# A change to a kernel

A Trainium2 kernel in Tile. Each change is traced through the code before it is run; then its result is given, and at the end why.

## The inputs

From the reference program:

~~~python
D_MODEL = 1024
BATCH = 1
SEQ = 512
DEPTH = 1
CHUNK = 64
ROPE_THETA = 10000.0
RMS_EPS = 1e-6
NEG_INF = -1e30
A_HEADS = 8
A_HEAD_DIM = 64
A_WIDTH = A_HEADS * A_HEAD_DIM
IDX_HEADS = 8
IDX_DIM = 64
IDX_ROPE_DIM = 32
TOPK_MAX = 256
SPARSE_Q_BLOCK = 32
B_HEADS = 8
B_NOPE_DIM = 64
B_ROPE_DIM = 32
B_QK_DIM = B_NOPE_DIM + B_ROPE_DIM
B_V_DIM = 64
B_WIDTH = B_HEADS * B_V_DIM
Q_LORA = 384
KV_LORA = 256
DENSE_Q_BLOCK = 128
D_MIX = A_WIDTH + B_WIDTH
IN_SPLITS = (A_WIDTH, A_WIDTH, A_WIDTH, A_WIDTH, IDX_HEADS * IDX_DIM, IDX_DIM, IDX_HEADS,
             Q_LORA, KV_LORA, B_ROPE_DIM, B_WIDTH)
D_IN = 4 * A_WIDTH + IDX_HEADS * IDX_DIM + IDX_DIM + IDX_HEADS + Q_LORA + KV_LORA + B_ROPE_DIM + B_WIDTH
kernel_name = "hybrid_dsa_mla_parallel_heads"
_drawn_inputs = setup_inputs
def setup_inputs(seed: int = 0) -> dict:
    key = jax.random.key(seed)
    ks = jax.random.split(key, 12)
    f32 = jnp.float32
    def gain(k, n):
        return 1.0 + 0.02 * jax.random.normal(k, (DEPTH, n), f32)
    x = jax.random.normal(ks[0], (BATCH, SEQ, D_MODEL), f32)
    norm_gain = gain(ks[1], D_MODEL)
    w_in = jax.random.normal(ks[2], (DEPTH, D_MODEL, D_IN), f32) * D_MODEL ** -0.5
    a_q_norm = gain(ks[3], A_HEAD_DIM)
    a_k_norm = gain(ks[4], A_HEAD_DIM)
    b_q_latent_norm = gain(ks[5], Q_LORA)
    b_kv_latent_norm = gain(ks[6], KV_LORA)
    w_uq = jax.random.normal(ks[7], (DEPTH, Q_LORA, B_HEADS * B_QK_DIM), f32) * Q_LORA ** -0.5
    w_ukv = jax.random.normal(ks[8], (DEPTH, KV_LORA, B_HEADS * (B_NOPE_DIM + B_V_DIM)), f32) * KV_LORA ** -0.5
    b_q_norm = gain(ks[9], B_QK_DIM)
    b_k_norm = gain(ks[10], B_QK_DIM)
    w_out = jax.random.normal(ks[11], (DEPTH, D_MIX, D_MODEL), f32) * D_MIX ** -0.5
    return {"x": x, "norm_gain": norm_gain, "w_in": w_in, "a_q_norm": a_q_norm,
            "a_k_norm": a_k_norm, "b_q_latent_norm": b_q_latent_norm,
            "b_kv_latent_norm": b_kv_latent_norm, "w_uq": w_uq, "w_ukv": w_ukv,
            "b_q_norm": b_q_norm, "b_k_norm": b_k_norm, "w_out": w_out}
def setup_inputs(seed=0):
    import zlib
    import numpy as np
    out = dict(_drawn_inputs(seed))
    spreads = {}
    factors = {'norm_gain': 6.317,
     'a_q_norm': 8.0,
     'a_k_norm': 8.0,
     'b_q_latent_norm': 8.0,
     'b_kv_latent_norm': 8.0,
     'b_q_norm': 8.0,
     'b_k_norm': 8.0}
    for name, (base, spread) in spreads.items():
        noise = np.random.default_rng([zlib.crc32(name.encode()), seed]).standard_normal(out[name].shape)
        drawn = base * np.exp(spread * noise) if base else spread * noise
        out[name] = __import__('jax').numpy.asarray(drawn.astype(out[name].dtype))
    for name, factor in factors.items():
        out[name] = (out[name] * factor).astype(out[name].dtype)
    return out
~~~

## The kernel

This version passes the check below.

~~~python
from contextlib import ExitStack
import numpy as np
import concourse.bass as bass
import concourse.tile as tile
from concourse import mybir
from concourse._compat import with_exitstack
F32 = mybir.dt.float32
F32R = mybir.dt.float32r
AF = mybir.ActivationFunctionType
OP = mybir.AluOpType
AX = mybir.AxisListType
S = 512
D = 1024
NT = S // 128
EPS = 1e-6
NEG = -1e30
TOPK = 128
COL = {"q_a": 0, "k_a": 512, "v_a": 1024, "g_a": 1536, "q_i": 2048, "k_i": 2560,
       "c_q": 2632, "c_kv": 3016, "k_rope": 3272, "g_b": 3304}
def constants():
    pos = np.arange(S, dtype=np.float32)
    def table(d):
        half = d // 2
        freqs = np.power(10000.0, -np.arange(half) * 2.0 / d).astype(np.float32)
        ang = (pos[:, None] * freqs[None, :]).astype(np.float64)
        c, s = np.cos(ang), np.sin(ang)
        t = np.stack([np.concatenate([c, c], 1), np.concatenate([-s, s], 1)], 1)
        return t.reshape(NT, 128, 2, d).transpose(1, 2, 0, 3).reshape(128, -1).astype(np.float32)
    q = np.arange(128)
    mask = np.where((q[None, :] // 64) <= (q[:, None] // 64), 0.0, NEG).astype(np.float32)
    wide = np.concatenate([np.zeros((128, 384), np.float32), mask], 1)
    freqs = np.power(10000.0, -np.arange(16) * 2.0 / 32).astype(np.float32)
    ang = (pos[None, :] * freqs[:, None]).astype(np.float64)
    c, s = np.cos(ang), np.sin(ang)
    head = np.stack([np.concatenate([c, c, np.ones((32, S))]), np.concatenate([-s, s, np.zeros((32, S))])], 1)
    feat = np.concatenate([head, head]).reshape(128, -1).astype(np.float32)
    return np.ascontiguousarray(
        np.concatenate([table(64), table(32), np.eye(128, dtype=np.float32), wide, feat], 1))
AHEAD = 8
BANKS = {"mm": 3, "tr": 2, "sc": 2, "pv": 1}
LAG_KI = 7500
LAG_SMALL = 2500
LAG_QI = 3000
LAG_SCALE = 4200
LAG_QA = 6800
LAG_KA = 10500
KEEP_SMALL = 8
KEEP_QI = 5
KEEP_GATE = 9
KEEP_QK = 9
KEEP_LATENT = 6
KEEP_EXP = 4
KEEP_UP = 4
WARM = 11
QI_SKEW = 1.99
QI_BANK = "sc", "sc", "pv", "mm"
QI_POOL = True
TK = (2, 5, 5, 13, 12, 6)
I0, I2 = 4, 18
B0, B1, B2, B3, B4 = 9, 84, 23, 11, 7
F0 = 6
A0, A1, OA = 2, 62, 18
W_A = (3, 2, 2)
STEPS_B = [("q", 0, 3), ("t", 1, 2), ("q", 0, 2), ("v", -2, 0), ("p", -1, 0), ("q", 0, 1), ("v", -2, 1),
           ("t", 1, 1), ("q", 0, 0), ("p", -1, 1), ("t", 1, 0), ("p", -1, 2)]
STEPS_A = [("q", 0, 3), ("q", 0, 2), ("v", -2, 0), ("v", -2, 1), ("q", 0, 1), ("p", -1, 1), ("p", -1, 0),
           ("q", 0, 0), ("p", -1, 2)]
DRAIN_B = [("p", 0, 2), ("v", -1, 0), ("p", 0, 0), ("v", -1, 1), ("p", 0, 1), ("v", 0, 0), ("v", 0, 1)]
DRAIN_A = [("v", -1, 0), ("p", 0, 0), ("v", -1, 1), ("p", 0, 1), ("v", 0, 0), ("p", 0, 2), ("v", 0, 1)]
TURN_BANK = ("pv", "tr", "tr")
PT_BANK_B = ("tr", "mm", "tr")
PT_BANK_A = ("mm", "tr", "tr")
Z_POOL_B, Z_POOL_A = (1, 3), (3, 0)
@with_exitstack
def layer(ctx: ExitStack, tc: tile.TileContext, x, norm_gain, w_in, a_q_norm, a_k_norm, b_q_latent,
          b_kv_latent, w_uq, w_ukv, b_q_norm, b_k_norm, w_out, cst, out):
    nc = tc.nc
    P = ctx.enter_context(tc.tile_pool(name="sb", bufs=1))
    PS = ctx.enter_context(tc.tile_pool(name="ps", bufs=1, space=bass.MemoryType.PSUM))
    ctx.enter_context(tc.manual_schedule(engines={mybir.EngineType.PE}))
    E = lambda e: nc.gpsimd if e == "P" else nc.vector
    BUFS = {"tmp": 5, "sml": 12, "b8": 4, "qk8": 4, "V": 2, "gm": 11, "bq": 2, "pt2": 4, "pt1": 4, "wst": 3, "wh": 9,
            "wl": 9, "z0": 2, "z1": 2, "z2": 2, "z3": 2, "m8": 4}
    def sb(tag, shape, dt=F32, name=None):
        return P.tile(list(shape), dt, name=name or tag, tag=tag, bufs=BUFS[tag])
    def tmp(shape=(128, 512)):
        return sb("tmp", shape)
    def small(n):
        return sb("sml", (128, n))
    def psum(tag):
        return PS.tile([128, 512], F32, name=tag, tag=tag, bufs=BANKS[tag])
    def f32(ap):
        return ap.bitcast(F32)
    def rows(ap, n):
        return bass.AP(tensor=ap.tensor, offset=ap.offset, ap=[[0, 128], [1, n]])
    def tok(t):
        return slice(t * 128, t * 128 + 128)
    clock = [0.0]
    waiting = []
    def matmul(o, l, r, start, stop):
        nc.tensor.matmul(o, l, r, start=start, stop=stop)
        clock[0] += max(r.shape[-1], 128) * 0.417
    def transpose(o, i, idn):
        nc.tensor.transpose(o, i, idn)
        clock[0] += 107.0
    def later(ns, fn, served=False):
        waiting.append((clock[0] + ns, len(waiting), fn, served))
    def serve(served=True):
        due = [w for w in waiting if w[0] <= clock[0] and w[3] == served]
        if due:
            w = min(due, key=lambda e: e[:2])
            waiting.remove(w)
            w[2]()
        return due
    def tick():
        while serve(False):
            pass
    def settle():
        while waiting:
            w = min(waiting, key=lambda e: e[:2])
            waiting.remove(w)
            w[2]()
    def run(g):
        for _ in g:
            tick()
    def take(g, n):
        for _ in range(n):
            if next(g, None) is None:
                return
            yield 1
    def weave(*streams):
        live = [[g, n, 0] for g, n in streams]
        while live:
            s = min(live, key=lambda e: e[2] / e[1])
            if next(s[0], None) is None:
                live.remove(s)
            s[2] += 1
            tick()
    def low(g, offset):
        while True:
            with tc.high_priority(offset=-offset):
                if next(g, None) is None:
                    return
            yield 1
    def mm3(o, lh, ll, rh, rl, first, last):
        matmul(o, lh, rh, first, False)
        matmul(o, lh, rl, False, False)
        matmul(o, ll, rh, False, last)
    def mm3w(o, lh, ll, rh, rl, first, last):
        matmul(o, lh, rh, first, False)
        matmul(o, ll, rh, False, False)
        matmul(o, lh, rl, False, last)
    def mm2(o, l, rh, rl, first, last):
        matmul(o, l, rh, first, False)
        matmul(o, l, rl, False, last)
    xv = x.rearrange("(t p) d -> p t d", p=128)
    xin = [sb("qk8", (128, 2, D), name=f"xin{i}") for i in range(2)]
    ident = P.tile([128, 128], F32, name="ident")
    grow = sb("z0", (128, 128), name="grow")
    wst = sb("qk8", (128, 8, 104), name="smw")
    wv = w_in.rearrange("(k p) c -> p k c", p=128)
    SWH, SWL = sb("V", (128, 8, 104), F32R, "swh"), sb("V", (128, 8, 104), F32R, "swl")
    for t in range(NT):
        nc.sync.dma_start(xin[t // 2][:, t % 2], xv[:, t])
    nc.gpsimd.memset(ident, 1.0)
    nc.gpsimd.affine_select(ident, ident, pattern=[[-1, 128]], compare_op=OP.is_equal, fill=0.0, base=0, channel_multiplier=1)
    nhalf = P.tile([128, 8], F32, name="nhalf")
    nc.gpsimd.memset(nhalf, -0.5)
    epsc = P.tile([128, 1], F32, name="epsc")
    nc.gpsimd.memset(epsc, EPS)
    def rsqrt(dst, src):
        return nc.gpsimd.tensor_tensor(dst, src, nhalf[:, :src.shape[-1]], op=OP.pow)
    copies, subs, dsubs, used = [], [], [], [0]
    def after(v, u):
        tc.add_manual_dep(v.ins, u.ins.name, mybir.DependencyInfo(
            mybir.DependencyClass.NoSync, mybir.DependencyReason.DATA), reason="order")
    def chain(*ins):
        for v, u in zip(ins[1:], ins):
            after(v, u)
    zero = sb("pt2", (128, 512), name="zero")
    nc.vector.memset(zero, 0.0)
    warm = psum("tr")
    for _ in range(WARM):
        matmul(warm, zero[:, 0:128].bitcast(F32R), zero.bitcast(F32R), True, True)
    reach = sb("z1", (128, 256), name="reach")
    nc.scalar.dma_start(reach[0:16, 0:16], x.rearrange("(p r) d -> p r d", r=16)[16:32, 0, 0:16])
    wake = P.tile([128, 1], F32, name="wake")
    wake_ = nc.scalar.activation(wake, epsc, AF.Square)
    for d in (nc.scalar.dma_start(grow[0:8], norm_gain.rearrange("(k p) -> k p", p=128)),
              nc.scalar.dma_start(grow[8:11], b_q_latent.rearrange("(k p) -> k p", p=128)),
              nc.scalar.dma_start(grow[11:13], b_kv_latent.rearrange("(k p) -> k p", p=128))):
        after(d, wake_)
    def first(ins, m):
        for c in copies[used[0] + 1 + m:]:
            after(c, ins)
    plan, where, done = [], {}, []
    IN = {"q_a": 0, "k_a": 512, "v_a": 1024, "g_a": 1536, "q_i": 2048, "g_b": 3304}
    def weight(name, eng="P", high="A"):
        part = None
        if "/" in name:
            name, part = name.split("/")
        if name in IN:
            w, k0, k1, c, n = w_in, 0, 8, IN[name], 512
        elif name == "c_q":
            w, k0, k1, c, n = w_in, 0, 8, 2632, 384
        elif name == "c_kv":
            w, k0, k1, c, n = w_in, 0, 8, 3016, 256
        elif name[:3] == "ukv":
            w, k0, k1, c, n = w_ukv, 0, 2, 512 * int(name[3]), 512
        elif name[:2] == "uq":
            w, k0, k1, c, n = w_uq, 0, 3, 384 * int(name[2]), 384
        else:
            k0, k1 = {"ob": (4, 8), "oa": (0, 3), "oz": (3, 4)}[name[:2]]
            w, c, n = w_out, 512 * int(name[2]), 512
        ks = list(range(k0, k1))
        if part:
            a, b = part.split(":")
            ks = ks[int(a):int(b)]
        for i, k in enumerate(ks):
            where[name, k - k0] = len(plan)
            plan.append((w, k, c, n, eng[i % len(eng)], high[i % len(high)]))
    def chunk(w, k, c, n, eng, he):
        st = sb("gm" if len(done) < 8 else "wst", (128, n), name="wst")
        nc.sync.dma_start(st, w[k * 128:(k + 1) * 128, c:c + n])
        h = sb("wh", (128, n), F32R)
        l = sb("wl", (128, n), F32R)
        if he == "A":
            copies.append(nc.scalar.copy(h, st))
        else:
            copies.append(E(he).tensor_copy(h, st))
        i = E(eng).tensor_tensor(l, st, f32(h), op=OP.subtract)
        (subs if eng == "P" else dsubs).append(i)
        return h, l
    def small_weights():
        for a in range(0, 8, 4):
            ks = slice(a, a + 4)
            nc.sync.dma_start(wst[:, ks, 72:104], wv[:, ks, 3272:3304])
            nc.sync.dma_start(wst[:, ks, 0:72], wv[:, ks, 2560:2632])
    def wt(name, i, ahead=AHEAD):
        j = where[name, i]
        used[0] = max(used[0], j)
        while len(done) < min(len(plan), j + ahead):
            if len(done) == 8:
                small_weights()
            done.append(chunk(*plan[len(done)]))
        return done[j]
    weight("c_kv", "P", "PPAAAAAA")
    weight("q_i", "PPPD")
    weight("c_q", "P")
    for n in ("g_b/0:2", "ukv0", "g_b/2:3", "uq0", "g_b/3:5", "ukv1", "g_b/5:6", "uq1", "g_b/6:8"):
        weight(n, "P")
    for n in ("g_a", "q_a", "k_a", "v_a", "ob0", "ob1", "oa0", "oa1", "oz0", "oz1"):
        weight(n, *{'oa1': ('PPPD', 'AD'), 'oz1': ('PPPD',)}.get(n, "P"))
    def tok_jobs(name, nk, lh, ll, n, tiles, use, c=0, mm3=mm3):
        def job(t):
            def step(a, k):
                h, l = wt(name, k)
                mm3(a[:, :n], lh(k)[:, tok(t)], ll(k)[:, tok(t)], h[:, c:c + n], l[:, c:c + n], k == 0, k == nk - 1)
            return nk, step, lambda a: use(t, a)
        return [job(t) for t in tiles]
    def feat_jobs(name, nk, rh, rl, tiles, use):
        def job(c, m):
            def step(a, k):
                h, l = name(k) if callable(name) else wt(name, k)
                mm3(a[:m], h[:, c:c + m], l[:, c:c + m], rh(k), rl(k), k == 0, k == nk - 1)
            return nk, step, lambda a: use((c, m), a)
        return [job(c, m) for c, m in tiles]
    def stream(jobs, group=2, banks=("mm",), skew=True):
        order, start = [], 0
        for i, (nk, _, _) in enumerate(jobs):
            s = start if skew else start - start % nk
            order += [(s + k, i, k) for k in range(nk)]
            start += nk / group if skew in (True, False) else skew
        acc = {}
        for _, i, k in sorted(order):
            nk, step, use = jobs[i]
            if k == 0:
                acc[i] = psum(banks[i % len(banks)])
            step(acc[i], k)
            if k == nk - 1:
                use(acc.pop(i))
            yield 1
    gains = P.tile([128, 13], F32, name="gains")
    XH = [sb("b8", (128, 4, S), F32R, f"xh{i}") for i in range(2)]
    XL = [sb("b8", (128, 4, S), F32R, f"xl{i}") for i in range(2)]
    def xh(k):
        return XH[k // 4][:, k % 4]
    def xl(k):
        return XL[k // 4][:, k % 4]
    SQ, TTR, POW, SCL = {}, {}, {}, {}
    for t in range(NT):
        xt = xin[t // 2][:, t % 2]
        r = small(4)
        sq = tmp(), tmp()
        SQ[t] = nc.scalar.activation(sq[0], xt[:, 0:512], AF.Square, scale=D ** -0.5, accum_out=r[:, 0:1])
        TTR[t] = nc.vector.tensor_tensor_reduce(sq[1], xt[:, 512:], xt[:, 512:], 1.0 / D, EPS, OP.mult, OP.add, r[:, 1:2])
        POW[t] = nc.gpsimd.tensor_tensor(r[:, 2:3], r[:, 0:1], r[:, 1:2], op=OP.add), rsqrt(r[:, 3:4], r[:, 2:3])
        SCL[t] = []
        for xs in (xt[:, 0:512], xt[:, 512:]) if t in (0, 2) else (xt,):
            e = nc.gpsimd if t == 9 else nc.vector
            if t == 9:
                SCL[t].append(e.tensor_scalar(xs, xs, r[:, 3:4], 0.0, op0=OP.mult, op1=OP.add))
            else:
                SCL[t].append(e.tensor_scalar(xs, xs, r[:, 3:4], None, op0=OP.mult))
    xb, XA, XD = {}, {}, {}
    XB = ("mm", "mm", "mm", "pv"), ("sc", "sc", "mm", "mm")
    def x_turn(t, ks=range(8)):
        hf = t // 2
        for k in ks:
            c = (k // 4) * 256 + (t % 2) * 128
            if c == 0:
                xb[hf, k % 4] = psum(XB[hf][k % 4])
            transpose(xb[hf, k % 4][:, c:c + 128], xin[hf][:, t % 2, k * 128:k * 128 + 128], ident)
    def x_split(hf):
        for k in range(8):
                p, h, l = [xb[hf, k % 4][:, (k // 4) * 256:(k // 4) * 256 + 256]] + [
                    f(k)[:, hf * 256:hf * 256 + 256] for f in (xh, xl)]
                XA[hf, k] = nc.scalar.activation(h, p, AF.Copy, scale=gains[:, k:k + 1])
                XD[hf, k] = nc.vector.scalar_tensor_tensor(l, p, gains[:, k:k + 1], f32(h), op0=OP.mult, op1=OP.subtract)
    cs32 = P.tile([128, 2, NT, 32], F32, name="cs32")
    wide = P.tile([128, 512], F32, name="wide")
    gb = P.tile([128, 2, 96], F32, name="gb")
    ga = P.tile([128, 2, 64], F32, name="ga")
    def table(dst, raw, g, d):
        h = d // 2
        after(nc.gpsimd.tensor_tensor(dst[:, 0], raw[:, 0], g[:, None, :].to_broadcast([128, NT, d]), op=OP.mult), SINE[-1])
        for a, b in ((0, h), (h, 0)):
            after(nc.gpsimd.tensor_tensor(dst[:, 1, :, a:a + h], raw[:, 1, :, a:a + h],
                                          g[:, None, b:b + h].to_broadcast([128, NT, h]), op=OP.mult), SINE[-1])
    TB = [P.tile([128, 2, NT, 32], F32, name=f"tb{i}") for i in range(2)]
    TA = [P.tile([128, 2, NT, 64], F32, name=f"ta{i}") for i in range(2)]
    gcol = P.tile([128, 3], F32, name="gcol")
    def tables():
        raw = tmp((128, 2, NT, 64))
        nc.sync.dma_start(raw, cst[:, 0:512])
        for i in range(2):
            table(TB[i], cs32, gb[:, i, 64:96], 32)
        nc.gpsimd.memset(gcol[:, 0:1], 1.0)
        nc.gpsimd.tensor_tensor(gcol[0:64, 0:1], gcol[0:64, 1:2], gcol[0:64, 2:3], op=OP.mult)
        for i in range(2):
            table(TA[i], raw, ga[:, i], 64)
    def halves(ap):
        return ap.rearrange("p h (s d) -> p h s d", s=2)
    def rope_mul(m1, m2, src, tab, t, heads, d):
        h = d // 2
        nc.vector.tensor_tensor(
            halves(m2), halves(src)[:, :, ::-1, :],
            tab[:, 1, t].rearrange("p (s d) -> p s d", s=2)[:, None].to_broadcast([128, heads, 2, h]), op=OP.mult)
        nc.vector.tensor_tensor(m1, src, tab[:, 0, t][:, None, :].to_broadcast([128, heads, d]), op=OP.mult)
    def split(h, l, p):
        return nc.scalar.copy(h, p), nc.vector.tensor_tensor(l, p, f32(h), op=OP.subtract)
    sm = P.tile([128, NT, 40], F32, name="sm")
    HALF = slice(0, 64), slice(64, 128)
    KIH = sb("z3", (128, S), F32R, "kih")
    KIL = sb("z3", (128, S), F32R, "kil")
    QSUM, SINE = [], []
    def use_small(_, a):
        st, m = tmp(), tmp()
        first(nc.scalar.copy(st[64:104], a[64:104]), KEEP_SMALL)
        w = sb("bq", (64, S))
        nc.vector.stream_shuffle(w, a[0:64], [(i + 16) % 32 for i in range(32)])
        nc.vector.tensor_tensor(a[0:64], a[0:64], turns[0][0:64], op=OP.mult)
        nc.gpsimd.tensor_tensor(w, w, turns[1][0:64], op=OP.mult)
        nc.vector.tensor_tensor(a[0:64], a[0:64], w, op=OP.add)
        for u in range(2):
            nc.scalar.copy(KIH[HALF[u]], a[0:64])
        for u in range(2):
            kil = nc.vector.tensor_tensor(KIL[HALF[u]], a[0:64], f32(KIH[0:64]), op=OP.subtract)
        def turn():
            p = psum("tr")
            for t in range(NT):
                transpose(p[:, t * 40:t * 40 + 40], st[64:104, tok(t)], ident[64:104, 64:104])
            p3 = p[:, :160].rearrange("p (t c) -> p t c", t=NT)
            nc.scalar.copy(sm, p3)
            nc.scalar.activation(sm[:, :, 0:8], sm[:, :, 0:8], AF.Copy, scale=512 ** -0.5)
        later(LAG_SMALL, turn)
    dve = [None]
    cq, ckv, cqs, ckvs = [], [], [], []
    def latent(a, gcol, hl, sqs, tag):
        h = sb(tag, (128, S), F32R, "lath")
        l = sb(tag, (128, S), F32R, "latl")
        sq = tmp()
        g = gains[:, gcol + len(hl):gcol + len(hl) + 1]
        e = nc.scalar.activation(h, a, AF.Copy, scale=g)
        first(e, KEEP_LATENT)
        after(nc.scalar.activation(sq, a, AF.Square), e)
        dve[0] = nc.vector.scalar_tensor_tensor(l, a, g, f32(h), op0=OP.mult, op1=OP.subtract).ins
        if sqs:
            nc.gpsimd.tensor_tensor(sqs[0], sqs[0], sq, op=OP.add)
        else:
            sqs.append(sq)
        hl.append((h, l))
    def lat_q(_, a):
        latent(a, 8, cq, cqs, "gm")
    def lat_kv(_, a):
        latent(a, 11, ckv, ckvs, "pt2")
    def qi_jobs():
        def job(g):
            def step(a, k):
                h, l = wt("q_i", k)
                mm3(a[:, :384], h[:, tok(g)], l[:, tok(g)], xh(k)[:, 128:], xl(k)[:, 128:], k == 0, k == 7)
            return 8, step, lambda a: use_qi(g, a)
        return [job(g) for g in range(4)]
    x_turn(0)
    gp = psum("sc")
    transpose(gp[:, :13], grow[:13], ident[:13, :13])
    gains_ = nc.scalar.copy(gains, gp[:, :13])
    x_turn(1, (0, 4, 1, 5, 2, 6, 3, 7))
    x_split(0)
    kv_acc = [psum("tr") for _ in range(2)]
    def kv_step(hf, j, k):
        c, m = slice(hf * 256, hf * 256 + 256), slice(j * 128, j * 128 + 128)
        h, l = wt("c_kv", k, 9 if hf else 9 - k)
        mm3(kv_acc[j][:, c], h[:, m], l[:, m], xh(k)[:, c], xl(k)[:, c], hf == 0 and k == 0, hf == 1 and k == 7)
    for e in "T20145 00 10 01 11 02 12 03 13 T22637 04 14 05 15 06 T301234567 16 07 17".split():
        if e[0] == "T":
            x_turn(int(e[1]), map(int, e[2:]))
        else:
            kv_step(0, int(e[0]), int(e[1]))
    x_split(1)
    SWA, SWD = [], []
    for a in range(0, 8, 4):
        ks = slice(a, a + 4)
        SWA.append(nc.scalar.copy(SWH[:, ks], wst[:, ks]))
    for a in range(0, 8, 4):
        ks = slice(a, a + 4)
        SWD.append(nc.vector.tensor_tensor(SWL[:, ks], wst[:, ks], f32(SWH[:, ks]), op=OP.subtract))
    xa, xd = [[f[hf, k] for hf in range(2) for k in range(8)] for f in (XA, XD)]
    chain(wake_, SQ[0], SQ[1], SQ[2], gains_, xa[0], xa[1], xa[2], xa[3], copies[2], xa[4], copies[3], xa[5], SQ[3], xa[6], copies[4], xa[7], copies[5], copies[6], copies[7], SWA[0], SWA[1], xa[8], xa[9], xa[10], xa[11], xa[12], xa[13], xa[14], xa[15])
    chain(TTR[0], TTR[1], *SCL[0], *SCL[1], TTR[2], *SCL[2], xd[0], xd[1], xd[2], xd[3], xd[4], TTR[3], xd[5], xd[6], xd[7], *SCL[3], xd[8], xd[9], xd[10], xd[11], xd[12], xd[13], xd[14], xd[15])
    chain(*POW[0], *POW[1], *POW[2], copies[0], subs[0], copies[1], subs[1], subs[2], subs[3], *POW[3], subs[4], subs[5], subs[6], subs[7])
    after(SWD[0], xd[15])
    sm_acc = psum("mm")
    for k in range(8):
        for j in range(2):
            kv_step(1, j, k)
    turns = [sb("gm", (128, S), name=f"turns{i}") for i in range(2)]
    nc.sync.dma_start(cs32, cst[:, 512:768])
    for i in range(2):
        nc.sync.dma_start(turns[i], cst[:, 1408 + i * S:1408 + i * S + S])
    for j in range(2):
        lat_kv(None, kv_acc[j])
    qi_ = stream(qi_jobs(), 4, QI_BANK, QI_SKEW)
    for k in range(8):
        mm3(sm_acc[:104], SWH[:, k], SWL[:, k], xh(k), xl(k), k == 0, k == 7)
        if k >= 8:
            run(take(qi_, 1))
    nc.sync.dma_start(wide, cst[:, 896:1408])
    for i, (b, a) in enumerate(((b_q_norm, a_q_norm), (b_k_norm, a_k_norm))):
        nc.sync.dma_start(gcol[0:64, 1 + i:2 + i], b[0:64].rearrange("(p o) -> p o", o=1))
        nc.sync.dma_start(gb[:, i], rows(b, 96))
        nc.sync.dma_start(ga[:, i], rows(a, 64))
    use_small(None, sm_acc)
    HALF = slice(0, 64), slice(64, 128)
    QI = [sb("qk8", (128, 4, 384), F32R, f"qi{u}") for u in range(2)]
    def use_qi(g, a):
        w = sb("bq", (128, 384))
        p = a[:, :384]
        nc.vector.stream_shuffle(w, p, [(i + 16) % 32 for i in range(32)])
        nc.vector.tensor_tensor(p, p, turns[0][:, 128:], op=OP.mult)
        sine = (nc.gpsimd if QI_POOL else nc.vector).tensor_tensor(w, w, turns[1][:, 128:], op=OP.mult)
        SINE.append(sine)
        QSUM.append(nc.vector.tensor_tensor(p, p, w, op=OP.add))
        for u in range(2):
            nc.scalar.copy(QI[u][HALF[u], g], p[HALF[u]])
        for u in range(2):
            nc.vector.tensor_tensor(QI[u][HALF[1 - u], g], p[HALF[u]], f32(QI[u][HALF[u], g]), op=OP.subtract)
    run(qi_)
    with tc.issue_after(subs[-1].ins):
        tables()
    masks = {0: wide[:, 384:512]}
    ACC = {t: P.tile([128, (t + 1) * 128], F32, name=f"acc{t}") for t in (1, 2, 3)}
    def index():
        for t in (3, 2, 1):
            n = (t + 1) * 128
            acc = masks[t] = ACC[t]
            for h in range(8):
                u = h % 2
                p = psum(("sc", "tr")[h % 2])
                matmul(p[:, :n], QI[u][:, h // 2, tok(t - 1)], KIH[:, :n], True, False)
                matmul(p[:, :n], QI[u][:, h // 2, tok(t - 1)], KIL[:, :n], False, True)
                r = p
                nc.scalar.activation(r[:, :n], p[:, :n], AF.Relu)
                w = sm[:, t, h:h + 1]
                if h == 0:
                    nc.vector.scalar_tensor_tensor(acc, r[:, :n], w, wide[:, 512 - n:], op0=OP.mult, op1=OP.add)
                else:
                    dve[0] = nc.vector.scalar_tensor_tensor(acc, r[:, :n], w, acc, op0=OP.mult, op1=OP.add).ins
                yield 1
    MR, MR_KEY = [], 40
    def topk():
        for _ in range(TOPK // 8):
            for t in (3, 2, 1):
                with tc.issue_after(dve[0]):
                    m = sb("m8", (128, 8))
                    nc.vector.max(m, masks[t])
                    MR.append(nc.vector.match_replace(masks[t], m, masks[t], -3e38))
                    dve[0] = MR[-1].ins
                yield 1
        for t in (1, 2, 3):
            nc.vector.tensor_scalar(masks[t], masks[t], -2e38, NEG, op0=OP.is_gt, op1=OP.mult)
    ix = index()
    lq = stream(feat_jobs("c_q", 8, xh, xl, [(0, 128), (128, 128), (256, 128)], lat_q), 3, ("mm",), True)
    run(take(lq, I0))
    weave((take(lq, I2), I2), (ix, 24))
    tk = topk()
    rl = P.tile([128, 8], F32, name="rl")
    rlx = P.tile([128, 16], F32, name="rlx")
    kr = P.tile([128, NT, 32], F32, name="kr")
    kb = P.tile([128, NT], F32, name="kb")
    t8 = P.tile([128, 16], F32, name="t8")
    def latent_scales():
        for i, (s, n) in ((1, (ckvs[0], 256)), (0, (cqs[0], 384))):
            p = psum("tr")
            for t in range(NT):
                transpose(p[:, tok(t)], s[:, tok(t)], ident)
            c = slice(8 + 4 * i, 12 + 4 * i)
            if i:
                nc.vector.tensor_reduce(t8[:, c], p.rearrange("p (t c) -> p t c", t=NT), axis=AX.X, op=OP.add)
            else:
                m = tmp()
                for t in range(NT):
                    nc.scalar.activation(m[:, tok(t)], p[:, tok(t)], AF.Copy, accum_out=t8[:, 8 + t:9 + t])
            nc.vector.tensor_scalar(t8[:, 4 * i:4 * i + 4], t8[:, c], 1.0 / n, EPS, op0=OP.mult, op1=OP.add)
        rsqrt(rl, t8[:, 0:8])
        nc.scalar.activation(rlx[:, 0:4], rl[:, 0:4], AF.Copy, scale=96 ** -0.5)
        nc.scalar.activation(rlx[:, 8:12], rl[:, 4:8], AF.Copy, scale=0.5)
        nc.scalar.activation(rlx[:, 12:16], rl[:, 0:4], AF.Copy, scale=-(96 ** -0.5))
    weave((lq, 24 - I0 - I2), (take(tk, TK[0]), TK[0]))
    gA, gB = [], []
    def gate_jobs(name, res):
        def use(_, a):
            g = sb("gm", (128, S), name="gate")
            first(nc.scalar.activation(g, a, AF.Tanh, scale=0.5), KEEP_GATE)
            dve[0] = nc.vector.scalar_tensor_tensor(g, g, 1.0, a, op0=OP.add, op1=OP.mult).ins
            res.append(g)
        return feat_jobs(name, 8, xh, xl, [(i * 128, 128) for i in range(4)], use)
    gb_ = stream(gate_jobs("g_b", gB), 4, ("pv", "mm", "mm", "mm"), 0.35)
    later(LAG_SCALE, latent_scales)
    weave((take(gb_, 8), 8), (take(tk, TK[1]), TK[1]))
    settle()
    sq = tmp((128, 2, NT, 32))
    ssr = small(4)
    src = sm[:, :, 8:40]
    nc.scalar.activation(sq[:, 0], src, AF.Square)
    nc.vector.tensor_reduce(ssr, sq[:, 0], axis=AX.X, op=OP.add)
    nc.vector.tensor_scalar(kb, ssr, 1.0 / 96, EPS, op0=OP.mult, op1=OP.add)
    nc.gpsimd.tensor_tensor(kr, src, TB[1][:, 0], op=OP.mult)
    nc.gpsimd.tensor_tensor(halves(sq[:, 1]), halves(src)[:, :, ::-1, :], halves(TB[1][:, 1]), op=OP.mult)
    nc.gpsimd.tensor_tensor(kr, kr, sq[:, 1], op=OP.add)
    nc.gpsimd.tensor_tensor(rlx[:, 4:8], t8[:, 4:8], rl[:, 4:8], op=OP.mult)
    nc.gpsimd.tensor_tensor(kb, kb, t8[:, 4:8], op=OP.mult)
    nc.gpsimd.tensor_tensor(kr, kr, rlx[:, 4:8][:, :, None].to_broadcast([128, NT, 32]), op=OP.mult)
    KST, VB, QST = {}, {}, {}
    nqb = P.tile([128, NT, 8], F32, name="nqb")
    def up_kv(hf):
        K = KST[hf] = sb("qk8", (128, NT, 4, 96), name="kst")
        V = VB[hf] = sb("V", (128, NT, 4, 128), F32R, "vb")
        def use(t, a):
            a3 = a.rearrange("p (h d) -> p h d", h=4)
            sq = tmp((128, 4, 64))
            r = small(8)
            first(nc.scalar.activation(sq, a3[:, :, 0:64], AF.Square, scale=96 ** -0.5), KEEP_UP)
            first(nc.scalar.activation(V[:, t, :, 0:64], a3[:, :, 64:128], AF.Copy, scale=rlx[:, 8 + t:9 + t]), KEEP_UP)
            nc.vector.tensor_reduce(r[:, 0:4], sq, axis=AX.X, op=OP.add)
            nc.scalar.activation(r[:, 0:4], r[:, 0:4], AF.Identity, bias=kb[:, t:t + 1])
            nc.vector.scalar_tensor_tensor(V[:, t, :, 64:128], a3[:, :, 64:128], rlx[:, 8 + t:9 + t],
                                           f32(V[:, t, :, 0:64]), op0=OP.mult, op1=OP.subtract)
            rsqrt(r[:, 4:8], r[:, 0:4])
            nc.gpsimd.tensor_tensor(K[:, t, :, 64:96], kr[:, t][:, None, :].to_broadcast([128, 4, 32]),
                                    r[:, 4:8][:, :, None].to_broadcast([128, 4, 32]), op=OP.mult)
            nc.vector.tensor_tensor(K[:, t, :, 0:64], a3[:, :, 0:64],
                                    r[:, 4:8][:, :, None].to_broadcast([128, 4, 64]), op=OP.mult)
        yield from stream(tok_jobs(f"ukv{hf}", 2, lambda k: ckv[k][0], lambda k: ckv[k][1], 512, range(NT), use), 1, ("sc", "tr"))
    def up_q(hf):
        Q = QST[hf] = sb("qk8", (128, NT, 4, 96), name="qst")
        def use(t, a):
            a3 = a[:, :384].rearrange("p (h d) -> p h d", h=4)
            sq = tmp((128, 4, 96))
            r = small(8)
            m = tmp((128, 4, 32))
            first(nc.scalar.activation(sq, a3, AF.Square, scale=rlx[:, t:t + 1]), KEEP_UP)
            first(nc.scalar.copy(Q[:, t, :, 0:64], a3[:, :, 0:64]), KEEP_UP)
            rope_mul(Q[:, t, :, 64:96], m, a3[:, :, 64:96], TB[0], t, 4, 32)
            nc.vector.tensor_reduce(r[:, 0:4], sq, axis=AX.X, op=OP.add)
            nc.scalar.activation(r[:, 0:4], r[:, 0:4], AF.Identity, bias=epsc)
            rsqrt(r[:, 4:8], r[:, 0:4])
            nc.scalar.activation(nqb[:, t, hf * 4:hf * 4 + 4], r[:, 4:8], AF.Copy, scale=rlx[:, 12 + t:13 + t])
            nc.gpsimd.tensor_tensor(Q[:, t, :, 64:96], Q[:, t, :, 64:96], m, op=OP.add)
        yield from stream(tok_jobs(f"uq{hf}", 3, lambda k: cq[k][0], lambda k: cq[k][1], 384, range(NT), use), 1, ("sc", "tr"))
    def up(hf):
        yield from up_kv(hf)
        yield from up_q(hf)
    weave((up(0), 20), (take(gb_, 12), 12), (take(tk, TK[2]), TK[2]))
    weave((up(1), 20), (gb_, 12), (take(tk, TK[3]), TK[3]))
    PTB = [[(0, 0), (0, 1), (0, 2), (0, 3)], [(1, 1), (1, 2), (1, 3), (3, 3)], [(2, 2), (2, 3)]]
    def attention(heads, turn, score, mask, nq, V, gate, finish):
        Z, PT, OV, R = {}, {}, {}, {}
        SP, END, ZM = {}, {}, {}
        def qk(h, t):
            n = (t + 1) * 128
            sc = psum("sc")
            score(h, t, sc[:, :n], n)
            z = Z[h, t] = sb(f"z{t}", (128, n))
            if t % 2:
                R[h] = small(6)
            r, i = R[h], t % 2
            m = nc.vector.tensor_tensor_reduce(z, sc[:, :n], mask(t), nq(h, t), 3e38, OP.add, OP.min, r[:, i:i + 1])
            dve[0], ZM[h, t] = m.ins, m
            e = nc.scalar.activation(z, z, AF.Exp, bias=r[:, i:i + 1], scale=-1.0, accum_out=r[:, 2 + i:3 + i])
            if not turn:
                first(e, KEEP_EXP)
            if not turn and h == 1 and t >= 2:
                after(e, END[0][1])
                if t == 2:
                    after(m, END[0][0])
                    after(ZM[h, 3], m)
            elif not turn and h > 1 and t == 3:
                after(m, SP[h - 2, 0][1])
                if h == 7:
                    for v, u in zip((m, e), END[6]):
                        after(v, u)
            elif not turn and h == 6 and t in (1, 2):
                after(m, SP[h - 2, 2][1] if t == 2 else OV[h - 2, 1])
            if not turn and h and t == 0:
                after(e, SP[h - 1, 0][0])
            if turn and (h, t) == (0, 2):
                after(KSP[1], m)
            if not turn and (h, t) == (0, 0):
                after(VLOW[-1], m)
            if not turn and t == 1:
                after(END[h][0], m)
            if i:
                return
            END[h] = [nc.vector.reciprocal(r[:, 4:6], r[:, 2:4])]
            for u in (t + 1, t):
                z, w = Z[h, u], r[:, 4 + u % 2:5 + u % 2]
                if u in (Z_POOL_B if turn else Z_POOL_A):
                    nc.gpsimd.tensor_scalar(z, z, w, 0.0, op0=OP.mult, op1=OP.add)
                else:
                    END[h].append(nc.scalar.activation(z, z, AF.Copy, scale=w))
        def pt(h, b):
            p = psum((PT_BANK_B if turn else PT_BANK_A)[b])
            n = len(PTB[b]) * 128
            for i, (j, t) in enumerate(PTB[b]):
                transpose(p[:, tok(i)], Z[h, t][:, tok(j)], ident)
            tag = "pt2" if n == 512 else "pt1"
            ph, pl = sb(tag, (128, n), F32R, "ph"), sb(tag, (128, n), F32R, "pl")
            SP[h, b] = split(ph, pl, p[:, :n])
            if not turn:
                first(SP[h, b][0], KEEP_EXP)
            if not turn and b == 2:
                for v, u in zip(SP[h, 2], SP[h, 0]):
                    after(v, u)
                if h == 6:
                    ADD["pl"] = SP[h, 2][1]
                    if ("oa", 0, 0) in ADD:
                        after(ADD["oa", 0, 0], ADD["pl"])
            PT[h, b] = ph, pl
            if turn and b == 1 and h > 1:
                serve()
        def pv(h, part):
            v = [V(h, j) for j in range(NT)]
            if part == 0:
                OV[h] = psum("pv")
                mm2(OV[h], v[0], *PT[h, 0], True, False)
                return
            o = OV[h]
            h1, l1 = PT[h, 1]
            mm2(o[:, 128:], v[1], h1[:, :384], l1[:, :384], False, False)
            mm2(o[:, 256:], v[2], *PT[h, 2], False, False)
            mm2(o[:, 384:], v[3], h1[:, 384:], l1[:, 384:], False, True)
            if h % 2 == 0:
                OV["ov"] = tmp()
            ov = OV["ov"]
            d, s = (slice(0, 64), slice(64, 128)) if h % 2 == 0 else (slice(64, 128), slice(0, 64))
            nc.scalar.copy(ov[d], o[s])
            OV[h, 1] = nc.vector.tensor_tensor(ov[d], o[d], ov[d], op=OP.add)
            if h % 2:
                eng = nc.vector if not turn and h == n - 1 else (nc.vector if turn else nc.gpsimd)
                eng.tensor_tensor(ov, ov, gate(h // 2), op=OP.mult)
                mh, ml = finish(h // 2)
                nc.scalar.copy(mh, ov)
                (nc.vector if h == 5 else eng).tensor_tensor(ml, ov, f32(mh), op=OP.subtract)
        a, n = heads[0], heads[-1] + 1
        fns = dict(q=qk, t=turn, v=pv, p=pt)
        def ops(i):
            for f, d, x in STEPS_B if turn else STEPS_A:
                yield fns[f], i + d, x
        def drain():
            h = n - 1
            for f, d, x in DRAIN_B if turn else DRAIN_A:
                yield fns[f], h + d, x
        for i in range(a, n + 1):
            for f, h, x in ops(i) if i < n else drain():
                if a <= h < n:
                    f(h, x)
                    yield 1
    BT, A, KSP = {}, {}, {}
    KL = P.tile([128, 4, S], F32R, name="kl")
    def turn_b(h, w):
        src, ts = (KST, range(NT)) if w == 2 else (QST, (2 * w, 2 * w + 1))
        n = len(ts) * 128
        p = psum(TURN_BANK[w])
        for i, t in enumerate(ts):
            transpose(p[:96, tok(i)], src[h // 4][:, t, h % 4], ident)
        if w == 2:
            assert not A.get("k_a")
            hl = KL.rearrange("p g c -> p (g c)")[:96, h % 2 * 1024:h % 2 * 1024 + 1024].rearrange("p (u c) -> p u c", u=2)
        else:
            hl = sb("bq", (96, 2, n), F32R, "bhl")
        if w == 2:
            KSP[h] = split(hl[:, 0], hl[:, 1], p[:96, :n])[1]
        else:
            nc.scalar.activation(hl[:, 0], p[:96, :n], AF.Copy, scale=gcol[:96, 0:1])
            nc.vector.scalar_tensor_tensor(hl[:, 1], p[:96, :n], gcol[:96, 0:1], f32(hl[:, 0]), op0=OP.mult, op1=OP.subtract)
        BT[h, w] = hl[:, 0], hl[:, 1]
    def score_b(h, t, o, n):
        (qh, ql), (kh, kl) = BT[h, t // 2], BT[h, 2]
        mm3(o, qh[:, tok(t % 2)], ql[:, tok(t % 2)], kh[:, :n], kl[:, :n], True, True)
    MB, ADD = {}, {}
    def finish_b(p):
        if p == 3:
            MB[p] = [sb("bq", (128, S), F32R, x) for x in ("mbh", "mbl")]
        else:
            MB[p] = [sb("gm", (128, S), F32R, x) for x in ("mbh", "mbl")]
        return MB[p]
    att_b = attention(range(8), turn_b, score_b, lambda t: wide[:, 512 - (t + 1) * 128:], lambda h, t: nqb[:, t, h:h + 1],
                      lambda h, j: VB[h // 4][:, j, h % 4], lambda p: gB[p], finish_b)
    DUP = lambda b, a, e=nc.sync: e.dma_start(f32(b), f32(a))
    nqa = P.tile([128, NT, 8], F32, name="nqa")
    def proj(name, tab):
        def use(t, a):
            q, m = tmp((128, 8, 64)), tmp((128, 8, 64))
            r = small(16)
            a3 = a.rearrange("p (h d) -> p h d", h=8)
            first(nc.scalar.activation(m, a3, AF.Square, scale=0.125), KEEP_QK)
            nc.vector.tensor_reduce(r[:, 0:8], m, axis=AX.X, op=OP.add)
            c = q if name == "q_a" else a3
            rope_mul(c, m, a3, tab, t, 8, 64)
            nc.scalar.activation(r[:, 0:8], r[:, 0:8], AF.Identity, bias=epsc)
            rsqrt(r[:, 8:16], r[:, 0:8])
            sum_ = (nc.gpsimd if name == "q_a" else nc.vector).tensor_tensor(q, c, m, op=OP.add)
            if name == "k_a" and t == NT - 1:
                after(MR[MR_KEY], sum_)
            if name == "q_a":
                nc.scalar.activation(nqa[:, t], r[:, 8:16], AF.Copy, scale=-0.125)
            else:
                dve[0] = nc.vector.tensor_tensor(q, q, r[:, 8:16][:, :, None].to_broadcast([128, 8, 64]), op=OP.mult).ins
            def turn():
                p = psum("sc" if name == "q_a" else "tr")
                q2 = q.rearrange("p h d -> p (h d)")
                for i in range(4):
                    transpose(p[:, tok(i)], q2[:, tok(i)], ident)
                if name not in A:
                    A[name] = [sb("qk8", (128, 4, S), F32R, f"{name}{u}") for u in range(2)]
                hi = q2.bitcast(F32R)
                lo = sb("tmp", (128, 512), F32R, "qlo") if name == "q_a" else None
                nc.scalar.copy(hi, p)
                l3 = lo.rearrange("p (h c) -> p h c", h=4) if lo is not None else KL[:, :, tok(t)]
                h3 = hi.rearrange("p (h c) -> p h c", h=4)
                nc.vector.tensor_tensor(l3, p.rearrange("p (h c) -> p h c", h=4), f32(h3), op=OP.subtract)
                for u in range(2):
                    a, b = [A[name][u][HALF[v], :, tok(t)] for v in (u, 1 - u)]
                    if name == "q_a":
                        DUP(a, h3[HALF[u]])
                        DUP(b, l3[HALF[u]])
                    else:
                        DUP(a, h3[HALF[u]], nc.scalar if u else nc.sync)
                        DUP(b, h3[HALF[u]], nc.scalar if u else nc.sync)
            later(LAG_QA if name == 'q_a' else LAG_KA, turn, name == "q_a")
        return tok_jobs(name, 8, xh, xl, 512, range(NT), use)
    VA, VLOW = {}, []
    def proj_v():
        def use(t, a):
            a3 = a.rearrange("p (h d) -> p h d", h=8)
            if t % 2 == 0:
                VA[t // 2] = sb("V", (128, 2, 8, 128), F32R, "va")
            v = VA[t // 2][:, t % 2]
            nc.scalar.activation(v[:, :, 0:64], a3, AF.Copy, scale=0.5)
            VLOW.append(nc.vector.scalar_tensor_tensor(v[:, :, 64:128], a3, 0.5, f32(v[:, :, 0:64]),
                                                       op0=OP.mult, op1=OP.subtract))
            dve[0] = VLOW[-1].ins
        return tok_jobs("v_a", 8, xh, xl, 512, range(NT), use)
    fb = stream(gate_jobs("g_a", gA) + proj("q_a", TA[0]) + proj("k_a", TA[1]) + proj_v(), skew=True)
    for i, w in enumerate((2, 1, 0)):
        run(take(fb, W_A[i]))
        turn_b(0, w)
    run(take(fb, 8 - sum(W_A)))
    weave((take(att_b, B0), B0), (take(fb, F0), F0))
    weave((take(att_b, B1 - B0), B1 - B0), (take(fb, 56 - F0), 56 - F0), (take(tk, TK[4]), TK[4]))
    weave((att_b, 100 - B1), (take(fb, B2), B2))
    waiting[:] = [w[:3] + (False,) for w in waiting]
    weave((take(fb, 40 - B2 - 8 + B3), 32 - B2 + B3), (take(tk, TK[5]), TK[5]))
    weave((take(fb, 32 - B3 - B4), 32 - B3 - B4), (tk, 48 - sum(TK)))
    MAH = sb("b8", (128, 4, S), F32R, "mah")
    MAL = sb("b8", (128, 4, S), F32R, "mal")
    QZ = [sb("tmp", (128, S), F32R, "qz") for _ in range(2)]
    def fill_qz(h):
        g, u = h // 2, h % 2
        DUP(QZ[u][HALF[u]], A["q_a"][u][HALF[u], g])
    for u in range(2):
        nc.gpsimd.memset(f32(QZ[u][HALF[1 - u]]), 0.0)
        fill_qz(u)
    def score_a(h, t, o, n):
        g, u = h // 2, h % 2
        matmul(o, A["q_a"][u][:, g, tok(t)], A["k_a"][u][:, g, :n], True, False)
        matmul(o, QZ[u][:, tok(t)], KL[:, g, :n], False, True)
        if t == 2 and 0 < h < 7:
            fill_qz(h + 1)
    att_a = attention(range(8), None, score_a, lambda t: masks[t], lambda h, t: nqa[:, t, h:h + 1],
                      lambda h, j: VA[j // 2][:, j % 2, h], lambda p: gA[p], lambda p: (MAH[:, p], MAL[:, p]))
    OB = [sb("b8", (128, NT, 512), name="ob") for _ in range(2)]
    ov_ = out.rearrange("(t p) d -> p t d", p=128)
    loads = [(c, t) for c in range(2) for t in range(NT)]
    def load():
        for c, t in loads[:1]:
            nc.sync.dma_start(OB[c][:, t], xv[:, t, c * 512:c * 512 + 512])
            del loads[0]
    load()
    load()
    def out_part(name, nk, mh, ml, last=False):
        jobs = []
        def job(c, t, a, n):
            def use(t, p):
                o = OB[c][:, t, a:a + n]
                ADD[name, c, t] = nc.vector.tensor_tensor(o, p[:, :n], o, op=OP.add)
                if (name, c, t) == ("oa", 0, 0) and "pl" in ADD:
                    after(ADD[name, c, t], ADD["pl"])
                load()
                if last:
                    (nc.scalar if (t + a // 256) % 2 else nc.sync).dma_start(ov_[:, t, c * 512 + a:c * 512 + a + n], o)
            return tok_jobs(f"{name}{c}", nk, mh, ml, n, [t], use, a)
        for c in range(2):
            for t in range(NT):
                if last and c == 1 and t == NT - 1:
                    jobs += job(c, t, 0, 256) + job(c, t, 256, 256)
                else:
                    jobs += job(c, t, 0, 512)
        yield from stream(jobs, skew=False)
    weave((fb, B4), (take(att_a, A0), A0))
    weave((take(att_a, A1 - A0), A1 - A0), (out_part("ob", 4, lambda k: MB[k][0], lambda k: MB[k][1]), 32))
    weave((att_a, 72 - A1), (out_part("oa", 3, lambda k: MAH[:, k], lambda k: MAL[:, k]), OA))
    run(out_part("oz", 1, lambda k: MAH[:, 3], lambda k: MAL[:, 3], True))
_INS = ["x", "norm_gain", "w_in", "a_q_norm", "a_k_norm", "b_q_latent_norm", "b_kv_latent_norm", "w_uq", "w_ukv",
        "b_q_norm", "b_k_norm", "w_out"]
def kernel(**inputs):
    import concourse.bacc as _bacc
    from concourse.bass_utils import run_bass_kernel_spmd as _run
    nc = _bacc.Bacc("TRN2", target_bir_lowering=False, num_devices=1)
    arrays, args = {}, []
    for name in _INS:
        a = np.ascontiguousarray(inputs[name])[0]
        arrays[f"in_{name}"] = a
        args.append(nc.dram_tensor(f"in_{name}", a.shape, mybir.dt.from_np(a.dtype), kind="ExternalInput").ap())
    c = constants()
    arrays["cst"] = c
    args.append(nc.dram_tensor("cst", c.shape, mybir.dt.from_np(c.dtype), kind="ExternalInput").ap())
    args.append(nc.dram_tensor("out", (S, D), F32, kind="ExternalOutput").ap())
    with tile.TileContext(nc, schedule_with_timeline_sim=True) as tc:
        layer(tc, *args)
    r = _run(nc, [arrays], core_ids=[0])
    return r.results[0]["out"].reshape(1, S, D)
~~~

## The check

Each version is built for the chip and then run in the instruction-level simulator with its race detector on. The run must end, and the outputs must be finite and agree with the reference within bounds. A version can fail by a data race, a semaphore race, a deadlock, NaN or inf, wrong values, a read of memory that it has not written, or a refusal by the build. The simulator fills memory that was never written with NaN and refuses most reads of bytes that still belong to an earlier tile. Tile gives a tile its slot at its first write; tiles of one tag take their slots in the order in which the code first writes them, while other ready work may be reordered; a deadlock over slots is found when the kernel is built.

## Change 1, to the kernel above

~~~diff
--- before.py
+++ after.py
@@ -244,7 +244,7 @@
                 small_weights()
             done.append(chunk(*plan[len(done)]))
         return done[j]
-    weight("c_kv", "P", "PPAAAAAA")
+    weight("c_kv", "DPDPPPPP", "A")
     weight("q_i", "PPPD")
     weight("c_q", "P")
     for n in ("g_b/0:2", "ukv0", "g_b/2:3", "uq0", "g_b/3:5", "ukv1", "g_b/5:6", "uq1", "g_b/6:8"):
@@ -426,9 +426,9 @@
         ks = slice(a, a + 4)
         SWD.append(nc.vector.tensor_tensor(SWL[:, ks], wst[:, ks], f32(SWH[:, ks]), op=OP.subtract))
     xa, xd = [[f[hf, k] for hf in range(2) for k in range(8)] for f in (XA, XD)]
-    chain(wake_, SQ[0], SQ[1], SQ[2], gains_, xa[0], xa[1], xa[2], xa[3], copies[2], xa[4], copies[3], xa[5], SQ[3], xa[6], copies[4], xa[7], copies[5], copies[6], copies[7], SWA[0], SWA[1], xa[8], xa[9], xa[10], xa[11], xa[12], xa[13], xa[14], xa[15])
-    chain(TTR[0], TTR[1], *SCL[0], *SCL[1], TTR[2], *SCL[2], xd[0], xd[1], xd[2], xd[3], xd[4], TTR[3], xd[5], xd[6], xd[7], *SCL[3], xd[8], xd[9], xd[10], xd[11], xd[12], xd[13], xd[14], xd[15])
-    chain(*POW[0], *POW[1], *POW[2], copies[0], subs[0], copies[1], subs[1], subs[2], subs[3], *POW[3], subs[4], subs[5], subs[6], subs[7])
+    chain(wake_, SQ[0], SQ[1], SQ[2], gains_, copies[0], xa[0], xa[1], copies[1], xa[2], copies[2], xa[3], xa[4], copies[3], xa[5], SQ[3], copies[4], xa[6], copies[5], xa[7], copies[6], copies[7], SWA[0], SWA[1], xa[8], xa[9], xa[10], xa[11], xa[12], xa[13], xa[14], xa[15])
+    chain(TTR[0], TTR[1], *SCL[0], *SCL[1], TTR[2], dsubs[0], xd[0], xd[1], *SCL[2], dsubs[1], xd[2], xd[3], xd[4], TTR[3], xd[5], xd[6], xd[7], *SCL[3], xd[8], xd[9], xd[10], xd[11], xd[12], xd[13], xd[14], xd[15])
+    chain(*POW[0], *POW[1], *POW[2], subs[0], subs[1], *POW[3], subs[2], subs[3], subs[4], subs[5])
     after(SWD[0], xd[15])
     sm_acc = psum("mm")
     for k in range(8):
~~~

### Trace

1. Hunks in order.
   - The `weight("c_kv", ...)` line changes the low-part engines to `DPDPPPPP` and puts all high copies on ScalarE. It touches tags `gm`, `wh` and `wl`.
   - The ScalarE chain gains `copies[0]` and `copies[1]` and moves other copies.
   - The VectorE chain gains `dsubs[0]` and `dsubs[1]` and moves `*SCL[2]` behind `xd[1]`.
   - The Pool chain loses the copies and ends at `subs[5]`.

2. Do the list indices exist? The first `kv_step(0,j,k)` calls `wt("c_kv", k, 9 - k)`, so `while len(done) < min(len(plan), 9)` builds chunks 0 to 8. Chunks 0 and 2 have eng D, giving `dsubs` two entries. Chunks 1, 3, 4, 5, 6, 7 give `subs[0..5]`. Chunk 8 is `q_i` with P and becomes `subs[6]`. `copies` has nine entries. Every index resolves, and `subs[5]` is chunk 7, so no list runs short.

3. Are the moved operands legal? `E(eng).tensor_tensor(l, st, f32(h), op=OP.subtract)` runs on VectorE with SBUF operands starting at partition 0. `nc.scalar.copy(h, st)` writes F32R from SBUF. All start in one quadrant, so the VectorE cross-quadrant hang condition of the Trainium skill (the VectorE page) is not met. The values are the same h and st - h.

4. Does `dsubs[0]` stall VectorE for ever? It needs `copies[0]`, behind `gains_`. `gains_` needs the `gp` transpose, behind `x_turn(0)`, which needs `SCL[0]`. In the VectorE chain `SCL[0]`, `SCL[1]` and `TTR[2]` precede `dsubs[0]`. `TTR[2]` needs its input and a `tmp` slot: tiles one to five are SQ0, TTR0, SQ1, TTR1, SQ2, and TTR2 reuses an early one. `SQ[2]` precedes `gains_`. No edge returns.

5. Does moving `SCL[2]` behind `xd[1]` close a loop with TensorE? TensorE order is `x_turn(0)`, `gp`, `x_turn(1)`, `T20145`. `xd[1]` needs `xa[1]` and the bank of `xb[0,1]`, finished by `x_turn(1)`. `xa[0]`, `xa[1]` follow `copies[0]`, which needs only a load and a `wh` slot. So `SCL[2]` is reachable before `T20145`. Those transposes take the two `sc` banks: one free, one after `gains_` releases `gp`. This closes.

6. `dsubs[1]` (chunk 2) needs `copies[2]`, after `xa[2]`. `xa[2]` reads `xb[0,2]`, already transposed, and does not need `xd[2]`. The wait therefore ends.

7. Order of first writes in `wl`: l0 `dsubs[0]`, l1 `subs[0]`, l2 `dsubs[1]`, l3 `subs[1]`, l4 `subs[2]`. `subs[0]` needs POW2 and `copies[1]`, both earlier than anything in `dsubs[1]`. `subs[1]` needs `copies[3]` (after `xa[4]`) and l2. `xa[4]` first writes `XH[1]`; in `b8` the order is XH0, XL0, XH1, XL1, so it needs `xd[0]`, which is behind `dsubs[0]`. Acyclic. Nine slots serve chunks 0 to 8 without reuse.

8. `T22637` needs two `mm` banks: `xb[0,0]` is freed by xa0, xa4, xd0, xd4; `xb[0,1]` by xa1, xa5, xd1, xd5. `xd[5]` follows `TTR[3]`, whose `tmp` tile follows that of `SQ[3]`. `SQ[3]` follows `xa[5]`, itself behind `copies[3]`. None needs `T22637`. Before it TensorE runs kv 0 to 3, needing `subs[1]` at most, met in step 7.

9. Next `04 14 05 15 06`: `subs[2]` follows POW3, which needs `SQ[3]`, `TTR[3]` and `subs[1]`. Chunk 6 needs `copies[6]` after `xa[7]`, and `subs[4]`. `xa[7]` reads `xb[0,3]` in `pv`, transposed already. `T301234567` needs `SCL[3]` after `xd[7]` and POW3. Then `xa[8]` follows `SWA[1]`, which needs only `wst` loads. The tail `16 07 17` needs `subs[5]`. All resolves.

10. Later users: `first` slices `copies` by plan index, unchanged; `issue_after(subs[-1].ins)` takes a later Pool subtract. `gm` slots of chunk loads now wait for VectorE readers in chunks 0 and 2, long finished before a latent tile reuses one. The added edges are NoSync order, while data waits come from tile tracking, so no unordered access opens.

11. Forecast: no fault was found. The riskiest new access is `dsubs[1]` between `SCL[2]` and `xd[2]`; it closes because `xa[2], copies[2]` sit before `xa[3]` with no dependence on later VectorE work.

Verdict before the run: it passes the check (chance of passing: 90 in 100).

### Result

The version passed the check.

## Why change 1 passed

A near version deadlocked:

~~~text
DeadlockException: Deadlock detected!
Tile wst_370 (needed by I-371, InstDMACopy from kernel.py::224) is waiting for a slot of tag 'wst' (without tag= or offset=, a tile's tag is its name) of pool 'sb' (bufs=3); all of that tag's slots are held by wst_251, wst_346, wst_358.
If the tiles on a line above must be live at the same time, raise bufs= for their tag or give some of them another tag.
  line 860, in kernel: with tile.TileContext(nc, schedule_with_timeline_sim=True) as tc:
~~~

From that version to this one:

~~~diff
--- before.py
+++ after.py
@@ -245,5 +245,5 @@
             done.append(chunk(*plan[len(done)]))
         return done[j]
-    weight("c_kv", "P", "PPAAAAAA")
+    weight("c_kv", "DPDPPPPP", "A")
     weight("q_i", "PPPD")
     weight("c_q", "P")
@@ -427,7 +427,7 @@
         SWD.append(nc.vector.tensor_tensor(SWL[:, ks], wst[:, ks], f32(SWH[:, ks]), op=OP.subtract))
     xa, xd = [[f[hf, k] for hf in range(2) for k in range(8)] for f in (XA, XD)]
-    chain(wake_, SQ[0], SQ[1], SQ[2], gains_, xa[0], xa[1], xa[2], xa[3], copies[2], xa[4], copies[3], xa[5], SQ[3], xa[6], copies[4], xa[7], copies[5], copies[6], copies[7], SWA[0], SWA[1], xa[8], xa[9], xa[10], xa[11], xa[12], xa[13], xa[14], xa[15])
-    chain(TTR[0], TTR[1], *SCL[0], *SCL[1], TTR[2], TTR[3], xd[0], *SCL[2], xd[1], xd[2], xd[3], xd[4], xd[5], xd[6], xd[7], *SCL[3], xd[8], xd[9], xd[10], xd[11], xd[12], xd[13], xd[14], xd[15])
-    chain(*POW[0], *POW[1], *POW[2], copies[0], subs[0], copies[1], subs[1], subs[2], subs[3], *POW[3], subs[4], subs[5], subs[6], subs[7])
+    chain(wake_, SQ[0], SQ[1], SQ[2], gains_, copies[0], xa[0], xa[1], copies[1], xa[2], copies[2], xa[3], xa[4], copies[3], xa[5], SQ[3], copies[4], xa[6], copies[5], xa[7], copies[6], copies[7], SWA[0], SWA[1], xa[8], xa[9], xa[10], xa[11], xa[12], xa[13], xa[14], xa[15])
+    chain(TTR[0], TTR[1], *SCL[0], *SCL[1], TTR[2], dsubs[0], xd[0], xd[1], *SCL[2], dsubs[1], xd[2], xd[3], xd[4], TTR[3], xd[5], xd[6], xd[7], *SCL[3], xd[8], xd[9], xd[10], xd[11], xd[12], xd[13], xd[14], xd[15])
+    chain(*POW[0], *POW[1], *POW[2], subs[0], subs[1], *POW[3], subs[2], subs[3], subs[4], subs[5])
     after(SWD[0], xd[15])
     sm_acc = psum("mm")
~~~

The fragile place is `TTR[3]` among the `xd` entries. The rules come from the text of the check and the code: Tile gives slots at first writes, which within a tag follow code order.

- In `tmp`, the tile of `SQ[3]` precedes that of `TTR[3]`.
- In `b8`, `x_split(0)` first writes XH[0], XL[0], XH[1], XL[1], so `xa[4]`, the first writer of XH[1], comes after `xd[0]`.
- The ScalarE chain has `xa[4]`, then `copies[3]`, `xa[5]`, `SQ[3]`.

The near version chained `TTR[2], TTR[3], xd[0]`. That closes a ring: `xd[0]` after `TTR[3]`, after `SQ[3]`, after `xa[5]`, after `xa[4]`, after `xd[0]`. This version and the original both have `xd[4], TTR[3], xd[5]`, so `xd[0]` runs first and the ring is open.

The other new waits also end. `dsubs[0]` needs `copies[0]`, behind `gains_`. `dsubs[1]` needs `copies[2]`, behind `xa[2]`, which reads a bank already transposed.

The message names only wst_370, waiting on three held `wst` slots. Likely that is downstream: the chunks from the ninth on hold the `wst` slots until their copies and subtracts run, and in the first-write order of `wh` and `wl` these come after the chained ones, which cannot run. The message does not print the ring. The c_kv engine assignment is not part of it; that line alone in the near version was not run.

On a chip. No chip run of this version is shown, and a pass in the simulator leaves that open.

The trace in hindsight. The forecast was right. Steps 7 and 8 decided it: step 7 orders `xa[4]` after `xd[0]` through `b8`, and step 8 orders `TTR[3]` after `SQ[3]` through `tmp`, itself after `xa[5]`. Together they are the near version's ring, open here. Recounted against the code: nine chunks, two in `dsubs`, `subs[0..5]` for chunks 1, 3, 4, 5, 6 and 7, and `subs[6]` for chunk 8. Step 11 singles out `dsubs[1]`, while the near run shows that the place of `TTR[3]` is at least as delicate. The pass settles the doubts over slots and chain edges in steps 4 to 9. No step leaned on a left-out line.

To carry over. When manual order chains across engines are rearranged, add the first-write order of each shared tag (here `tmp` and `b8`) as edges and look for a ring through both chains. The waiting tile in Tile's deadlock message may be only a downstream victim.
